# A change to a kernel

A Trainium2 kernel in raw Bass. Each change is traced through the code before it is run; then its result is given, and at the end why.

## The inputs

From the reference program:

~~~python
D_MODEL = 1024
BATCH = 1
SEQ = 512
DEPTH = 1
DEC_BATCH = 8
DEC_SEQ = 4
PAST_LEN = 1024
PAGE_SIZE = 128
HEAD_DIM = 64
N_HEADS = 8
KV_HEADS = 2
HPG = N_HEADS // KV_HEADS
ATTN_WIDTH = N_HEADS * HEAD_DIM
KV_WIDTH = KV_HEADS * HEAD_DIM
ROT_DIM = HEAD_DIM // 4
ROT_HALF = ROT_DIM // 2
ROPE_THETA = 500000.0
CMP_BLOCK = 32
CMP_STRIDE = 16
CMP_HIDDEN = 128
SEL_BLOCK = 64
TOP_N = 16
N_INIT_BLOCKS = 1
N_LOCAL_BLOCKS = 2
WINDOW = 512
QBLK = 128
GMLP_GROUPS = 4
CHUNK = 128
GMLP_GROUP_WIDTH = 128
GMLP_WIDTH = GMLP_GROUPS * GMLP_GROUP_WIDTH
N_BRANCH = 2
IN_WIDTH = ATTN_WIDTH + 6 * KV_WIDTH + 3 * N_HEADS + ATTN_WIDTH + 3 * GMLP_WIDTH + N_BRANCH * D_MODEL
NEG = -1e30
BIG = 1e30
EPS = 1e-6
kernel_name = 'nsa_gmlp_gated_hybrid_step'
~~~

The reference program's inputs, by name, type and shape:

~~~text
x_prompt: float32 [1, 512, 1024]
x_sample: float32 [8, 4, 1024]
cache_k_cmp: float32 [1, 80, 128, 2, 64]
cache_v_cmp: float32 [1, 80, 128, 2, 64]
cache_k_sel: float32 [1, 80, 128, 2, 64]
cache_v_sel: float32 [1, 80, 128, 2, 64]
cache_k_win: float32 [1, 8, 512, 2, 64]
cache_v_win: float32 [1, 8, 512, 2, 64]
page_table: int32 [8, 8]
norm_g: float32 [1, 1024]
w_in: float32 [1, 1024, 5400]
cmp_k_w1: float32 [1, 2048, 128]
cmp_k_b1: float32 [1, 128]
cmp_k_w2: float32 [1, 128, 64]
cmp_k_b2: float32 [1, 64]
cmp_v_w1: float32 [1, 2048, 128]
cmp_v_b1: float32 [1, 128]
cmp_v_w2: float32 [1, 128, 64]
cmp_v_b2: float32 [1, 64]
v_norm_g: float32 [1, 512]
v_norm_b: float32 [1, 512]
w_spatial: float32 [1, 4, 128, 128]
b_spatial: float32 [1, 4, 128]
w_pa: float32 [1, 512, 1024]
w_pb: float32 [1, 512, 1024]
w_o: float32 [1, 1024, 1024]
final_g: float32 [1024]
~~~

## The kernel

This version passes the check below. Parts that the changes do not touch are left out, as marked.

~~~python
from contextlib import ExitStack
import numpy as np
import concourse.bass as bass
from concourse import mybir
F32 = mybir.dt.float32
F32R = mybir.dt.float32r
I32 = mybir.dt.int32
U32 = mybir.dt.uint32
ALU = mybir.AluOpType
ACT = mybir.ActivationFunctionType
AX = mybir.AxisListType.X
P = 128
D = 1024
KD = D // P
TP, NB, TQ = 512, 8, 4
TS = NB * TQ
T = TP + TS
NT = TP // P
HALF = T // 2
G, J, H, DH = 2, 4, 8, 64
PAST, PAGE = 1024, 128
NCS = (PAST + TQ - 32) // 16 + 1
NCP = (TP - 32) // 16 + 1
NSEL = PAST // 64 + 1
QB = 4
NQ = NB // QB
NEG = -1e30
EPS = 1e-6
SCALE = DH ** -0.5
ROT = 16
# ... lines 31 to 42 left out
NRAW = 3
# ... lines 44 to 50 left out
NC_CONST = _layout([("ident", 128), ("causal", 512), ("cos_tok", 5 * ROT), ("sin_tok", 5 * ROT), ("cos_blk", NCS),
# ... lines 52 to 54 left out
def constants():
# ... lines 56 to 81 left out
    tok = np.arange(TS)
# ... lines 83 to 90 left out
    cs, ss = np.arange(NCS)[:, None] * 16, np.arange(NSEL)[None] * 64
# ... lines 92 to 104 left out
N_PARAM = _params([("norm_g", D), ("v_g", 512), ("v_b", 512), ("b_sp", 512), ("w2k", DH), ("w2kr", DH), ("w2v", DH),
                   ("b1k", 1), ("b1v", 1), ("b2k", 1), ("b2kr", 1), ("b2v", P)])
def plan():
    order, groups = [], []
    for s, (name, kind, _, _) in enumerate(SLOTS):
# ... lines 110 to 113 left out
    state = {"n": 0}
    def main(count):
        for _ in range(count):
            if state["n"] >= len(groups):
                return
            g = groups[state["n"]]
            order.append(g)
            state["n"] += 1
            first = next(n for n, x in enumerate(groups) if x[1] == g[1])
# ... lines 123 to 132 stand in the diff
    main(3)
    order += [("kT", 0)]
    main(2)
    order += [("rope", 1), ("gates",)]
    main(3)
    order += [("kT", 1), ("kTs",), ("wbd",)]
    main(3)
# ... lines 140 to 156 stand in the diff
        for b in range(QB * q, QB * q + QB):
            order += [("qkT", b)]
            main(1)
            order += [("qkS", b)]
# ... lines 161 to 192 stand in the diff
    pending = None
    for n in range(4):
        for d in range(4):
            for hf in range(2):
                order.append(("main", "wp", n, d, hf))
                if pending:
                    order.append(pending)
                    pending = None
                if n % 2:
                    pending = ("mlo", n // 2 * 4 + d, hf)
# ... lines 203 to 217 left out
ORDER, UNITS = plan()
# ... lines 219 to 224 left out
def t_uses(s):
    kind = s[0]
    if kind == "hT":
        return ["dve", "dve"]
    if kind in ("wsT", "wbd", "kT", "kTs", "qTs", "gr", "sp", "s_turn", "s_imp", "s_out", "cs"):
# ... lines 230 to 234 left out
    if kind == "qkT":
        return ["act", "dve", "act"]
    if kind == "s_pv":
# ... lines 238 to 244 stand in the diff
for _s in ORDER:
    T_AT[_s] = len(T_USE)
    T_USE += t_uses(_s)
RING = 3
LOADS = [(w, b) for w in ("kc", "vc") for b in list(range(NB)) + ["p"]] + \
        [(w, b) for b in range(NB) for w in ("ks", "kw")]
# ... lines 251 to 268 stand in the diff
    return max(n for n, x in enumerate(MAIN) if x[1] == sl) + 1
def hid_count(c):
    return [0, 2, 4, 5, 7, 9, 10][c]
# ... lines 272 to 274 left out
def nsa_gmlp_layer(nc, x_p, x_s, ck_cmp, cv_cmp, ck_sel, cv_sel, ck_win, cv_win, pages, w_in, w1k, w1v, w_sp,
# ... lines 276 to 279 left out
    with ctx:
        def sb(name, shape, dt=F32):
            return ctx.enter_context(nc.sbuf_tensor(name, shape, dt))
        def sem(name):
            return ctx.enter_context(nc.semaphore(name))
# ... lines 285 to 287 left out
        v_tok = sb("v_tok", [P, 2, NT + 1, P])
# ... lines 289 to 291 left out
        za = sb("za", [P, 4, T])
        cst = sb("cst", [P, NC_CONST])
        prm = sb("prm", [P, N_PARAM])
# ... lines 295 to 297 left out
        vc = sb("vc", [NCS, NB, P])
        kcp = sb("kcp", [P, G, NCP])
        vcp = sb("vcp", [NCP, P])
# ... lines 301 to 306 left out
        st = sb("st", [P, 128])
# ... lines 308 to 311 left out
        rows_sb = sb("rows_sb", [P, NB], U32)
        U = sb("U", [P, 13824])
        def cs(name, rows=P):
            return cst[0:rows, CONSTS[name][0]:CONSTS[name][1]]
        def pm(name, rows=P):
            return prm[0:rows, PARAMS[name][0]:PARAMS[name][1]]
        ident = cs("ident")
        penalty = penalty_sb[:, :]
        x_in = U[:, 0:5120].rearrange("p (i c) -> p i c", i=5)
        junk = U[:, 5120:6144]
        kq = U[:, 0:5120].rearrange("p (i c) -> p i c", i=5)
        vg = U[:, 5120:7680].rearrange("p (i c) -> p i c", i=5)
# ... lines 324 to 330 stand in the diff
        t1, t2 = U[:, 7680:7680 + 252], U[:, 7936:7936 + 252]
        rt = U[:, 13312:13824]
        vs = U[:, 0:4096].rearrange("p (b s d) -> p b s d", b=QB, s=8)
# ... lines 334 to 338 left out
        ps = U[:, 11264:12928]
        SEL, WIN, CMP = 0, 1056, 1600
        pb = U[:, 0:4096].rearrange("p (b j k) -> p b j k", b=2, j=J)
        ptb = U[:, 4096:6144].rearrange("p (r n) -> p r n", r=NPT)
# ... lines 343 to 345 left out
            n = 3 + 8 * b + d
            return sig[:, n if n < 16 else n - 16, :]
        wp = U[:, 0:4096].rearrange("p (r k c) -> p r k c", r=2, k=4)
# ... lines 349 to 355 stand in the diff
        v_loaded, wp_loaded = sem("v_loaded"), [sem("wp_loaded0"), sem("wp_loaded1")]
        xr_loaded, out_done, cmp_out = sem("xr_loaded"), sem("out_done"), sem("cmp_out")
        win_out, y_out = sem("win_out"), sem("y_out")
        rows_ready, ws_masked, rope_step = sem("rows_ready"), sem("ws_masked"), sem("rope_step")
        pads_zero, st_ready, mix_fn, pv_part, pt_used = (sem("pads_zero"), sem("st_ready"), sem("mix_fn"), sem("pv_part"),
                                                         sem("pt_used"))
        ssq_ready, root_in, root_done, h_ready = sem("ssq_ready"), sem("root_in"), sem("root_done"), sem("h_ready")
        hi_done, lo_done = sem("hi_done"), sem("lo_done")
        hT_hi, hT_lo = sem("hT_hi"), sem("hT_lo")
        main_done, main_act, main_dve = sem("main_done"), sem("main_act"), sem("main_dve")
        t_done, t_act, t_dve = sem("t_done"), sem("t_act"), sem("t_dve")
        gl_tanh, gate_ready = sem("gl_tanh"), sem("gate_ready")
# ... lines 368 to 374 stand in the diff
        s_bias, s_cexp, s_cp, s_pj, s_bias2, s_exp, s_p = (sem("s_bias"), sem("s_cexp"), sem("s_cp"), sem("s_pj"),
                                                           sem("s_bias2"), sem("s_exp"), sem("s_p"))
        o_done, o_row_ready, o_free = sem("o_done"), sem("o_row_ready"), sem("o_free")
        c_in, c_exp, c_p = sem("c_in"), sem("c_exp"), sem("c_p")
        p_scored, p_bias, p_masked, p_exp, p_scaled = (sem("p_scored"), sem("p_bias"), sem("p_masked"), sem("p_exp"),
                                                       sem("p_scaled"))
        mix_ready = sem("mix_ready")
        m_sum, m_hi, m_lo = sem("m_sum"), sem("m_hi"), sem("m_lo")
        f_ssq, f_ms, f_root, f_out = sem("f_ssq"), sem("f_ms"), sem("f_root"), sem("f_out")
        dve_step, act_step = sem("dve_step"), sem("act_step")
# ... lines 385 to 395 left out
        def wait_evacuated(eng, t):
            e = T_USE[t]
            eng.wait_ge(t_act if e == "act" else t_dve, count(T_USE, t + 1, e))
# ... lines 399 to 408 left out
        def tok(i):
            return slice(i * P, (i + 1) * P) if i < NT else slice(TP, T)
        def n_sp(i):
            return P if i < NT else TS
        def split_parts(sl, hf, r, w):
            ks = slice(4 * hf, 4 * hf + 4)
            hi, lo, x = w_hi[:, sl % 2, ks, 0:w], w_lo[:, sl % 2, ks, 0:w], raw[:, r, :, 0:w]
            if not SLOTS[sl][0].startswith("ZA"):
                return [(hi, lo, x)]
# ... lines 418 to 423 stand in the diff
        wo_dram = w_o.rearrange("(k p) n -> p k n", p=P)
        block = ctx.enter_context(nc.Block())
        @block.sync
        def _(sp):
            def load_raw(r):
                s, hf = divmod(r, 2)
                if s >= len(SLOTS):
                    return
                name, kind, c0, w = SLOTS[s]
                if r >= NRAW:
                    sp.wait_ge(lo_done, r - NRAW + 1)
                dst = raw[:, r % NRAW, :, 0:w]
                ks = slice(4 * hf, 4 * hf + 4)
                if name.startswith("ZA"):
                    n = int(name[2])
                    for g in range(G):
                        a = c0 + g * 256 + n * 128
                        sp.dma_start(raw[:, r % NRAW, :, g * 128:g * 128 + 128],
                                     w_dram[:, ks, a:a + 128]).then_inc(raw_loaded[r % NRAW], 16)
                elif kind == "wo":
# ... lines 444 to 456 stand in the diff
            n_win = 0
# ... lines 458 to 464 stand in the diff
                    sp.dma_start(w1_at[1], w1v.rearrange("(j p) n -> p j n", p=P)).then_inc(w1_loaded[1], 16)
                elif s[0] == "xt" and s[2] == 0 and s[1] % 3 < 2:
                    for b in range(2 * n_win, 2 * n_win + 2):
                        sp.dma_start(sk_win[b, 0:512 - TQ, :], ck_win[b, TQ:512, :]).then_inc(win_out, 16)
                        sp.dma_start(sv_win[b, 0:512 - TQ, :], cv_win[b, TQ:512, :]).then_inc(win_out, 16)
# ... lines 470 to 504 left out
        def _(pool):
# ... lines 506 to 537 left out
                pool.dma_start(dst_p.rearrange("(i p) c -> p i c", p=P), src_p).then_inc(done, 16)
                pool.dma_start(dst_s, src_s).then_inc(out_done, 16)
# ... lines 540 to 549 stand in the diff
                    pool.dma_start(ring[0:64, n % RING, :], src.rearrange("(m r) c -> m (r c)", r=8)).then_inc(done, 16)
                elif w == "kw":
                    pool.dma_start(ring[:, n % RING, 0:512], ck_win[b].rearrange("(m r) c -> m (r c)", r=4)).then_inc(done, 16)
                else:
                    src = {"kc": ck_cmp, "vc": cv_cmp, "ks": ck_sel}[w]
                    pool.indirect_dma_start(slot, None, src, bass.IndirectOffsetOnAxis(rows_sb[:, b:b + 1], 0)).then_inc(done, 16)
            loaded = [0]
            def load_upto(n):
                while loaded[0] < min(n, len(LOADS)):
                    load(loaded[0])
                    loaded[0] += 1
            new_rows = lambda d: d[:, 512 - TQ:512, :]
            for s in ORDER:
# ... lines 563 to 568 left out
                elif s[0] == "rope":
                    if s[1] < 2:
# ... lines 571 to 576 left out
                        else:
                            store(pk_win, new_rows(sk_win), kq[:, 0:NT, c0:c0 + 128], kq[0:TS, NT, c0:c0 + 128], out_done)
                            store(pv_win, new_rows(sv_win), v_tok[:, 1, 0:NT, :], v_tok[0:TS, 1, NT, :], out_done)
# ... lines 580 to 633 stand in the diff
                    act.wait_ge(raw_loaded[r % NRAW], raw_count(r))
                    if sl >= 2:
                        act.wait_ge(main_done, slot_used(sl - 2))
# ... lines 637 to 646 left out
                elif kind == "main" and s[1] != "wp":
# ... lines 648 to 653 left out
                    if mk == "tm":
                        i = s[2]
                        r = n_sp(i)
                        src = m[0:P, :] if i < NT else m[96:128, :]
# ... lines 658 to 687 left out
                elif kind == "gates":
                    wait_main_read(act, last_of("C0"))
                    nc.scalar.activation(gate[:, 0:NT, :], gate[:, 0:NT, :], ACT.Tanh, scale=0.5)
                    nc.scalar.activation(gate[0:TS, NT, :], gate[0:TS, NT, :], ACT.Tanh, scale=0.5).then_inc(gl_tanh, 1)
                elif kind == "qT":
# ... lines 693 to 712 stand in the diff
                    if c:
                        act.wait_ge(kc_done, c)
                    else:
                        act.wait_ge(rope_step, ROPE_STEPS[2])
                    if c % 3 < 2:
                        for g in range(G):
                            act.wait_ge(hid_sum, hid_count(c) + g + 1)
                            nc.scalar.activation(hid[:, g, :], S[g][:, 0:252], ACT.Gelu_apprx_tanh, bias=b1).then_inc(hid_ready, 1)
# ... lines 721 to 732 left out
                elif kind == "s_max":
                    q = s[1]
                    act.wait_ge(s_bias, q + 1)
                    nc.scalar.activation(ps[:, CMP:CMP + NCS], O[:, 0:NCS], ACT.Exp, bias=st[:, 31:32], scale=SCALE,
                                         accum_out=st[:, 32:33]).then_inc(s_cexp, 1)
                elif kind == "s_exp":
                    q = s[1]
                    act.wait_ge(s_bias2, q + 1)
                    nc.scalar.activation(ps[:, 0:1056], ps[:, 0:1056], ACT.Exp, bias=st[:, 46:47], scale=SCALE,
                                         accum_out=st[:, 48:49])
                    nc.scalar.activation(ps[:, WIN:WIN + 512], S[2][:, :], ACT.Exp, bias=st[:, 47:48], scale=SCALE,
                                         accum_out=st[:, 49:50])
                    nc.scalar.activation(ps[:, WIN + 512:WIN + 544], ps[:, WIN + 512:WIN + 544], ACT.Exp, bias=st[:, 47:48],
                                         scale=SCALE, accum_out=st[:, 50:51]).then_inc(s_exp, 1)
                elif kind == "s_pv":
                    for k in (1, 3):
                        act.wait_ge(t_done, t + k + 1)
                        dst = ptr[1]
                        if k == 3:
                            act.wait_ge(pv_part, 2 * s[1] + 1)
                        nc.scalar.copy(dst, TB[(t + k) % 2][:, :]).then_inc(t_act, 1)
# ... lines 754 to 756 left out
                elif kind in ("ct", "pt") and T_AT[s] < len(T_USE) and t_uses(s) == ["act"]:
                    act.wait_ge(t_done, t + 1)
                    r = PT_AT[s]
                    if r >= NPT:
# ... lines 761 to 767 stand in the diff
                    m = 80 + 20 * (u % 2)
                    for j in range(J):
                        ins = nc.scalar.activation(pb[:, u % 2, j, 0:n], pb[:, u % 2, j, 0:n], ACT.Exp, bias=st[:, m + 4 + j:m + 5 + j],
                                                   scale=SCALE, accum_out=st[:, m + 8 + j:m + 9 + j])
                    ins.then_inc(p_exp, 1)
                elif kind == "main" and s[1] == "wp" and s[2] % 2:
# ... lines 774 to 777 left out
                    nc.scalar.copy(h_hi[:, n // 2 * 4 + d, c], sig_at(0, n // 2 * 4 + d)[:, c]).then_inc(m_hi, 1)
                elif kind == "fin":
                    i = s[1]
                    k = [4, 0, 1, 2, 3].index(i)
                    r = slice(0, P) if i < NT else slice(96, 128)
# ... lines 783 to 789 stand in the diff
            steps = [0]
            def seq(ins):
# ... lines 792 to 813 stand in the diff
                    dve.wait_ge(hi_done, r + 1)
                    for hi, lo, x in split_parts(sl, hf, r % NRAW, w):
# ... lines 816 to 857 left out
                elif kind == "gr":
# ... lines 859 to 863 left out
                    v.tensor_reduce(gate_row[:, :, :], tmp[:, 0, 0:48].rearrange("p (q r h) -> p q r h", q=NQ, r=3), AX, ALU.add)\
                        .then_inc(t_dve, 1)
                elif kind == "ln":
                    for i in range(NT + 1):
# ... lines 868 to 870 left out
                        seq(v.bn_stats(st[0:r, 100:106], vg[0:r, i, :]))
                        seq(v.bn_aggr(st[0:r, 106:108], st[0:r, 100:106]))
# ... lines 873 to 880 stand in the diff
                        seq(v.tensor_scalar(x, x, st[0:r, 15 + i:16 + i], st[0:r, 25 + i:26 + i], ALU.subtract, ALU.mult))
                        seq(v.tensor_tensor(x, x, pm("v_g", r), ALU.mult))
                        v.tensor_tensor(x, x, pm("v_b", r), ALU.add).then_inc(vn_ready, 1)
                elif kind == "sp":
                    i = s[1]
                    dve.wait_ge(t_done, t + 1)
                    if i < NT:
                        v.tensor_tensor(sg[:, :, tok(i)], TB[t % 2][:, :].rearrange("p (g n) -> p g n", g=4),
                                        pm("b_sp").rearrange("p (g n) -> p g n", g=4), ALU.add).then_inc(t_dve, 1)
# ... lines 890 to 895 left out
                elif kind == "main" and s[1] != "wp" and SLOTS[s[1]][0][0] in "UZ":
# ... lines 897 to 906 left out
                    else:
# ... lines 908 to 911 left out
                        else:
                            v.scalar_tensor_tensor(f, f, 1.0, M[n % 2][:, 0:HALF], ALU.add, ALU.mult).then_inc(main_dve, 1)
                            wait_main_read(dve, s)
                            v.scalar_tensor_tensor(sg[:, tile, c], sg[:, tile, c], 0.5, f, ALU.mult, ALU.mult).then_inc(mix_fn, 1)
                elif kind == "xt" and T_USE[t] == "dve":
                    c, n = s[1], s[2]
                    dve.wait_ge(t_done, t + 1)
                    if n == 0 and c:
                        dve.wait_ge(hid_sum, hid_count(c))
# ... lines 921 to 932 stand in the diff
                    if c < 3:
                        nb, nn = (QB, NCS) if c < 2 else (1, NCP)
# ... lines 935 to 938 left out
                        if c < 2:
                            v.tensor_tensor(kcT[:, QB * c:QB * c + QB, :], t1.rearrange("p (b n) -> p b n", b=QB),
                                            t2.rearrange("p (b n) -> p b n", b=QB), ALU.add).then_inc(kc_ready, 1)
# ... lines 942 to 1007 left out
                elif kind == "s_pv":
                    q = s[1]
                    dve.wait_ge(t_done, t + 1)
                    tb = TB[t % 2]
# ... lines 1012 to 1054 left out
                elif kind in ("ct", "pt") and t_uses(s) == ["dve"]:
# ... lines 1056 to 1059 left out
                    rows = NCP if kind == "ct" else P
# ... lines 1061 to 1113 left out
                elif kind == "main" and SLOTS[s[1]][1] == "wo":
# ... lines 1115 to 1120 left out
                    v.scalar_tensor_tensor(x, M[n % 2][r, 0:256], 0.5, x, ALU.mult, ALU.add).then_inc(main_dve, 1)
                elif kind == "fin":
                    i = s[1]
                    k = [4, 0, 1, 2, 3].index(i)
                    r = slice(0, P) if i < NT else slice(96, 128)
# ... lines 1126 to 1132 stand in the diff
        def _(pe):
            mm = nc.tensor.matmul
            def passes(out, lhs, rhs, n):
# ... lines 1136 to 1139 left out
            for s in ORDER:
                kind = s[0]
                t = T_AT[s]
                tb = TB[t % 2]
                if kind in ("xt",) or t_uses(s):
                    wait_t_bank(pe, t)
                if kind == "hT":
                    i = s[1]
# ... lines 1148 to 1154 stand in the diff
                        for k in range(4):
                            kk = 4 * hf + k
                            ins = pe.transpose(TB[(t + hf) % 2][:, k * n:(k + 1) * n], x_in[0:n, i, kk * P:(kk + 1) * P], ident[0:n, 0:n])
                        ins.then_inc(t_done, 1)
                elif kind == "wsT":
                    pe.wait_ge(ws_masked, 1)
                    for g in range(4):
                        ins = pe.transpose(tb[:, g * P:(g + 1) * P], ws_raw[:, g, :], ident)
# ... lines 1163 to 1168 stand in the diff
                    pe.wait_ge(rope_step, ROPE_STEPS[s[1]])
                    for i in range(NT):
# ... lines 1171 to 1176 left out
                elif kind in ("qT", "qTs"):
# ... lines 1178 to 1180 left out
                    for j in range(J):
                        src = kq[0:n, i, 512 + j * P:512 + (j + 1) * P]
# ... lines 1183 to 1189 left out
                elif kind == "main":
# ... lines 1191 to 1206 left out
                    sl = s[1]
                    name, mk, _, w = SLOTS[sl]
                    pe.wait_ge(lo_done, 2 * sl + 2)
# ... lines 1210 to 1217 stand in the diff
                        ins = passes(out[:, 0:w], lambda a, k: hx[a][:, k, c], lambda b, k: wx[b][:, sl % 2, k, 0:w], KD)
                    else:
                        a_, hf = s[2], s[3]
# ... lines 1221 to 1223 left out
                elif kind == "sp":
# ... lines 1225 to 1227 left out
                    if i == NT:
                        wait_evacuated(pe, T_AT[("wbd",)])
                    for g in range(4):
                        w = wsT[:, g, :] if i < NT else w_bd[:, g, :]
                        ins = mm(tb[:, g * n:(g + 1) * n], vg[0:n, i, g * P:(g + 1) * P], w, start=True, stop=True)
                    ins.then_inc(t_done, 1)
# ... lines 1234 to 1248 stand in the diff
                    w, cc = part(c)
                    w1 = w1_at[c // 3]
                    pe.wait_ge(w1_loaded[c // 3], 16)
                    for k in range(8 if cc < 2 else 1):
                        if k >= (6 if cc < 2 else 0):
                            wait_evacuated(pe, T_AT[("xt", c, k)])
# ... lines 1255 to 1287 left out
                elif kind == "qkT":
                    b = s[1]
                    for k in range(3):
                        ld = LOAD_AT[("ks" if k < 2 else "kw", b)]
# ... lines 1292 to 1325 left out
                elif kind == "s_pv":
# ... lines 1327 to 1345 left out
                    for k in range(1, 4):
# ... lines 1347 to 1349 left out
                        src = (None, ptr[1], ptr[0], ptr[1])[k]
# ... lines 1351 to 1356 left out
                elif kind == "s_out":
                    pe.wait_ge(o_row_ready, s[1] + 1)
                    pe.transpose(tb[:, 0:P], o_row[:, :], ident).then_inc(t_done, 1)
                elif kind == "cs":
                    i = s[1]
                    if i == 0:
                        wait_evacuated(pe, T_AT[("qT", NT - 1)])
                        wait_evacuated(pe, T_AT[("kT", 1)])
                    for j in range(J):
                        ins = mm(tb[:, j * 2 * NCP:(j + 1) * 2 * NCP].rearrange("p (g n) -> p g n", g=G), qT[:, j, tok(i)], kcp[:, :, :], start=True, stop=True)
                    ins.then_inc(t_done, 1)
# ... lines 1368 to 1381 stand in the diff
                    i, g, y = UNITS[u]
                    n = (i + 1) * P
                    for j in range(J):
# ... lines 1385 to 1387 left out
                        if k == 0:
                            pe.wait_ge(s_exp, NQ)
                        mm(S[k % 3][:, 0:n], qT[:, j, tok(i)], k_pad[:, y, g, 0:n], start=True, stop=True).then_inc(p_scored, 1)
# ... lines 1391 to 1408 stand in the diff
def kernel(x_prompt, x_sample, cache_k_cmp, cache_v_cmp, cache_k_sel, cache_v_sel, cache_k_win, cache_v_win, page_table,
           norm_g, w_in, cmp_k_w1, cmp_k_b1, cmp_k_w2, cmp_k_b2, cmp_v_w1, cmp_v_b1, cmp_v_w2, cmp_v_b2,
           v_norm_g, v_norm_b, w_spatial, b_spatial, w_pa, w_pb, w_o, final_g):
# ... lines 1412 to 1414 left out
    def rows(a, n=P):
# ... lines 1416 to 1420 left out
    params = np.zeros((P, N_PARAM), np.float32)
# ... lines 1422 to 1438 left out
    for name, a in given:
        a = np.ascontiguousarray(a)
        arrays["in_" + name] = a
        args.append(nc.dram_tensor("in_" + name, a.shape, mybir.dt.from_np(a.dtype), kind="ExternalInput").ap())
# ... lines 1443 to 1452 left out
~~~

## The check

Each version is built for the chip and then run in the instruction-level simulator with its race detector on. The run must end, and the outputs must be finite and agree with the reference within bounds. A version can fail by a data race, a semaphore race, a deadlock, NaN or inf, wrong values, a read of memory that it has not written, or a refusal by the build. The simulator fills memory that was never written with NaN and refuses most reads of bytes that still belong to an earlier tile.

## Change 1, to the kernel above

~~~diff
--- before.py
+++ after.py
@@ -123,10 +123,15 @@
             at = state["n"] - 1 - first
             if g[1] >= 1 and at < 2:
                 order.append(("split", g[1] + 1, at))
-    order += [("norm",), ("split", 0, 0), ("split", 0, 1)]
-    order += [("hT", i) for i in range(NT + 1)]
-    order += [("split", 1, 0), ("split", 1, 1)]
-    main(5)
+    order += [("norm", 0), ("split", 0, 0), ("hT", 0), ("split", 0, 1), ("norm", 1)]
+    for i in range(NT + 1):
+        main(1)
+        if i < NT:
+            order += [("hT", i + 1)]
+        if i + 2 <= NT:
+            order += [("norm", i + 2)]
+        if i < 2:
+            order += [("split", 1, i)]
     order += [("out_cmp",), ("wsT",)]
     main(5)
     order += [("rope", 0)]
@@ -140,17 +145,24 @@
     order += [("gr",)]
     main(4)
     order += [("rope", 2)]
-    main(4)
+    main(3)
     order += [("qT", i) for i in range(NT)] + [("qTs",)]
-    main(6)
     for c in range(6):
-        if c == 0:
-            order += [("xt", c, n) for n in range(8)] + [("ln",), ("hid", c)]
-            order += [("sp", i) for i in range(NT + 1)]
-        else:
-            order += [("xt", c, n) for n in range(8 if c % 3 < 2 else 1)] + [("kc", c - 1)]
+        for n in range(8 if c % 3 < 2 else 1):
+            order += [("xt", c, n)]
+            if n % 2:
+                if c == 3 and n == 3:
+                    order += [("sp", i) for i in range(NT + 1)] + [("load_w1v",)]
+                main(0 if n == 1 and c % 3 == 0 else 1)
+                if c == 1 and n == 7:
+                    order += [("ln",)]
+            if c and n == (1 if c % 3 < 2 else 0):
+                order += [("kc", c - 1)]
+        if c == 2:
+            order += [("lnr",), ("ln2",)]
+        if c == 5:
             main(1)
-            order += [("hid", c)]
+        order += [("hid", c)]
     main(1)
     order += [("kc", 5)]
     for q in range(NQ):
@@ -161,32 +173,54 @@
         order += [("s_max", q)]
         main(1)
         order += [("s_turn", q)]
-        main(1 if q == 0 else 0)
+        main(1)
         order += [("s_imp", q)]
-        main(2 - q)
+        main(1)
         order += [("s_exp", q)]
-        main(2 - q)
+        main(1 - q)
         order += [("s_scale", q)]
-        main(1 - q)
         order += [("s_pv", q), ("s_out", q)]
-    assert state["n"] == 59
+    assert state["n"] <= 59
+    main(59 - state["n"])
     units = [(i, g, y) for i in range(NT) for g in range(G) for y in range(2)]
     limit = 35 + 8 + 16 + 16 + 10
+    pending = []
+    def products(keep):
+        while len(pending) > keep:
+            order.append(pending.pop(0))
+    def turn_unit(u):
+        for kt in range(units[u][0] + 1):
+            order.append(("pt", u, kt))
+            pending.append(("pp", u, kt))
+            products(2)
+    order += [("cs", 0)]
     for u, (i, g, y) in enumerate(units):
-        if g == 0 and y == 0:
-            order += [("cs", i)]
+        n = u % 4
         order += [("ps", u)]
+        if u:
+            order += [("pn", u - 1)]
+        else:
+            main(1)
+            order += [("cn", 0)]
         main(min(1, limit - state["n"]))
+        if n == 1:
+            order += [("cv", i, 0), ("cv", i, 1)]
         if u:
-            order += [("pt", u - 1, kt) for kt in range(units[u - 1][0] + 2)]
-        if g == 0 and y == 0:
+            turn_unit(u - 1)
+        if n == 0:
+            order += [("ct", i, 0), ("ct", i, 1)]
+        order += [("px", u)]
+        if n == 0:
+            products(0)
             order += [("oz", i - 1)] if i else []
-            order += [("cn", i)]
-        order += [("pn", u)]
-        main(min(1, limit - state["n"]))
-        if g == 0 and y == 0:
-            order += [("ct", i, 0), ("ct", i, 1)]
-    order += [("pt", len(units) - 1, kt) for kt in range(NT + 1)]
+        if n == 1 and i < NT - 1:
+            order += [("cs", i + 1)]
+        if n == 3 and i < NT - 1:
+            order += [("cn", i + 1)]
+    order += [("pn", len(units) - 1)]
+    main(min(1, limit - state["n"]))
+    turn_unit(len(units) - 1)
+    products(0)
     order += [("oz", NT - 1)]
     main(len(groups))
     order += [("load_wp", 0), ("load_wp", 1)]
@@ -238,7 +272,7 @@
         return ["dve", "act", "dve", "act"]
     if kind == "ct":
         return ["act" if s[2] else "dve"]
-    if kind == "pt" and s[2] <= UNITS[s[1]][0]:
+    if kind == "pt":
         return ["act" if (s[1] + s[2]) % 2 else "dve"]
     return []
 T_USE, T_AT = [], {}
@@ -251,18 +285,17 @@
 LOAD_AT = {x: n for n, x in enumerate(LOADS)}
 PT_AT = {}
 for _s in ORDER:
-    if _s[0] == "ct" or (_s[0] == "pt" and _s[2] <= UNITS[_s[1]][0]):
+    if _s[0] in ("ct", "pt"):
         PT_AT[_s] = len(PT_AT)
 NPT = 4
 def part(c):
     return ("kc" if c < 3 else "vc"), c % 3
-def packed_used(n):
-    w, b = LOADS[n]
+def load_freed(n):
+    w, b = LOADS[n - RING]
+    if w in ("ks", "kw"):
+        return T_AT[("qkT", b)] + (2 if w == "ks" else 3)
     c = (0 if w == "kc" else 3) + (2 if b == "p" else b // QB)
     return T_AT[("xt", c, 0 if b == "p" else 2 * (b % QB) + 1)] + 1
-def load_freed(n):
-    w, b = LOADS[n - RING]
-    return T_AT[("qkT", b)] + (2 if w == "ks" else 3)
 def raw_count(r):
     return sum(32 if SLOTS[n // 2][0].startswith("ZA") else 16 for n in range(r % NRAW, r + 1, NRAW))
 def slot_used(sl):
@@ -324,7 +357,6 @@
         ws_raw = U[:, 7680:8192].rearrange("p (g s) -> p g s", g=4)
         ring = U[:, 8192:11264].rearrange("p (r c) -> p r c", r=RING)
         w1_at = [U[:, 11264:13312].rearrange("p (j n) -> p j n", j=16), U[:, 4096:6144].rearrange("p (j n) -> p j n", j=16)]
-        packed = za[:, :, :].rearrange("p j t -> p (j t)")[:, 0:2048].rearrange("p (r c) -> p r c", r=2)
         xt = U[:, 0:4096].rearrange("p (q g m) -> p q g m", q=4, g=G)
         xtp = U[:, 0:512].rearrange("p (q g m) -> p q g m", q=4, g=G)
         hid = U[:, 13312:13312 + 504].rearrange("p (g n) -> p g n", g=G)
@@ -349,7 +381,9 @@
         xr = U[:, 0:5120].rearrange("p (i c) -> p i c", i=5)
         bank = [ctx.enter_context(nc.psum_tensor(n, [P, 512], F32)) for n in ("m0", "m1", "t0", "t1", "s0", "s1", "s2", "o")]
         M, TB, S, O = bank[0:2], bank[2:4], bank[4:7], bank[7]
-        x_loaded, const_loaded, small_loaded = sem("x_loaded"), sem("const_loaded"), sem("small_loaded")
+        x_loaded = [sem(f"x_loaded{n}") for n in range(NT + 1)]
+        norm_g_loaded, ident_loaded, const_loaded, small_loaded = (sem("norm_g_loaded"), sem("ident_loaded"),
+                                                                   sem("const_loaded"), sem("small_loaded"))
         raw_loaded = [sem(f"raw_loaded{n}") for n in range(NRAW)]
         w1_loaded = [sem("w1k_loaded"), sem("w1v_loaded")]
         ring_loaded = [sem(f"ring_loaded{n}") for n in range(RING)]
@@ -368,7 +402,6 @@
         var_ready, std_ready, vn_ready = sem("var_ready"), sem("std_ready"), sem("vn_ready")
         wsT_ready, kT_ready, new_ready, qbd_ready = sem("wsT_ready"), sem("kT_ready"), sem("new_ready"), sem("qbd_ready")
         wbd_ready = sem("wbd_ready")
-        repacked = sem("repacked")
         hid_sum, hid_ready, kc_done, kc_ready = sem("hid_sum"), sem("hid_ready"), sem("kc_done"), sem("kc_ready")
         act_fn = sem("act_fn")
         qk_done = sem("qk_done")
@@ -418,6 +451,13 @@
             xs = x.rearrange("p k (g j d) -> p k g j d", g=G, j=2)
             return [(*(a[:, :, j * P:(j + 1) * P].rearrange("p k (g d) -> p k g d", g=G) for a in (hi, lo)), xs[:, :, :, j, :])
                     for j in range(2)]
+        def xt_parts(c, n, tb):
+            if c % 3 == 2:
+                return [(xtp[64 * r:64 * r + 64, :, g, :], tb[64 * g:64 * g + 64, 256 * r:256 * r + 256].rearrange("p (q m) -> p q m", q=4))
+                        for r in range(2) for g in range(G)]
+            b, r = divmod(n, 2)
+            return [(xt[64 * r:64 * r + 64, :, g, b * P:(b + 1) * P], tb[64 * g:64 * g + 64, :].rearrange("p (q m) -> p q m", q=4))
+                    for g in range(G)]
         def last_of(name):
             return ("main", SLOT[name], NT, 0)
         w_dram = w_in.rearrange("(k p) n -> p k n", p=P)
@@ -444,13 +484,20 @@
                     sp.dma_start(dst, wo_dram[:, ks, c0:c0 + w]).then_inc(raw_loaded[r % NRAW], 16)
                 else:
                     sp.dma_start(dst, w_dram[:, ks, c0:c0 + w]).then_inc(raw_loaded[r % NRAW], 16)
-            for i in range(NT):
-                sp.dma_start(x_in[:, i, :], x_p[tok(i), :]).then_inc(x_loaded, 16)
-            sp.dma_start(x_in[0:TS, NT, :], x_s).then_inc(x_loaded, 16)
-            sp.dma_start(prm[:, 0:N_PARAM], params).then_inc(const_loaded, 16)
-            sp.dma_start(cst[:, :], consts).then_inc(const_loaded, 16)
-            for r in range(NRAW):
-                load_raw(r)
+            def load_x(i):
+                sp.dma_start(x_in[0:n_sp(i), i, :], x_p[tok(i), :] if i < NT else x_s).then_inc(x_loaded[i], 16)
+            load_x(0)
+            sp.dma_start(pm("norm_g"), params[:, 0:D]).then_inc(norm_g_loaded, 16)
+            sp.dma_start(ident, consts[:, 0:P]).then_inc(ident_loaded, 16)
+            load_raw(0)
+            load_raw(1)
+            load_x(1)
+            load_x(2)
+            load_raw(2)
+            load_x(3)
+            load_x(4)
+            sp.dma_start(prm[:, D:N_PARAM], params[:, D:N_PARAM]).then_inc(const_loaded, 16)
+            sp.dma_start(cst[:, P:NC_CONST], consts[:, P:NC_CONST]).then_inc(const_loaded, 16)
             sp.dma_start(pages_sb[:, :], pages).then_inc(small_loaded, 16)
             sp.dma_start(ws_raw, w_sp).then_inc(small_loaded, 16)
             sp.dma_start(w1_at[0], w1k.rearrange("(j p) n -> p j n", p=P)).then_inc(w1_loaded[0], 16)
@@ -458,7 +505,7 @@
             for s in ORDER:
                 if s[0] == "split":
                     load_raw(2 * s[1] + s[2] + NRAW)
-                elif s == ("hid", 0):
+                elif s == ("load_w1v",):
                     sp.wait_ge(vn_ready, NT + 1)
                     sp.wait_ge(t_done, T_AT[("sp", NT)] + 1)
                     sp.wait_ge(out_done, 16 * N_OUT)
@@ -540,10 +587,9 @@
             def load(n):
                 w, b = LOADS[n]
                 if n >= RING:
-                    if LOADS[n - RING][0] in ("kc", "vc"):
-                        pool.wait_ge(repacked, n - RING + 1)
-                    else:
-                        pool.wait_ge(t_done, load_freed(n))
+                    pool.wait_ge(t_done, load_freed(n))
+                if (w, b) == ("kc", "p"):
+                    pool.wait_ge(cmp_out, 32)
                 slot, done = ring[:, n % RING, :], ring_loaded[n % RING]
                 if b == "p":
                     src = pk_cmp if w == "kc" else pv_cmp
@@ -580,54 +626,42 @@
                     else:
                         wait_main_read(pool, last_of("A1"))
                         rope_all(512, H)
-                elif s == ("ln",):
+                elif s == ("ln2",):
                     pool.wait_ge(vn_ready, NT + 1)
                     pool.dma_start(s_chunk, vg[0:TS, NT, :]).then_inc(out_done, 16)
                 elif s[0] == "xt" and s[2] % 2 == 0:
                     w, c = part(s[1])
-                    n = LOAD_AT[(w, "p" if c == 2 else c * QB + s[2] // 2)]
-                    if n == 0:
-                        pool.wait_ge(cmp_out, 32)
-                    rows = P if c < 2 else 64
-                    pool.wait_ge(ring_loaded[n % RING], 16 * (n // RING + 1))
-                    if n >= 2:
-                        pool.wait_ge(t_done, packed_used(n - 2))
-                    for g in range(G):
-                        ins = pool.tensor_copy(packed[0:rows, n % 2, :].rearrange("p (q g r d) -> p q g r d", q=4, g=G, r=2)[:, :, g],
-                                               ring[0:rows, n % RING, :].rearrange("p (q r g d) -> p q r g d", q=4, r=2, g=G)[:, :, :, g, :])
-                    ins.then_inc(repacked, 1)
-                    load_upto(n + RING + 1)
+                    load_upto(LOAD_AT[(w, "p" if c == 2 else c * QB + s[2] // 2)] + RING + 1)
                 elif s[0] == "qkT":
                     b = s[1]
-                    if b % QB == 0:
-                        if b == 0:
-                            pool.wait_ge(hid_sum, 10)
-                            pool.wait_ge(kc_done, 6)
-                            pool.wait_ge(kc_ready, 6)
-                        else:
-                            pool.wait_ge(o_done, b // QB)
-                        for n in range(QB):
-                            pool.indirect_dma_start(U[:, n * 1024:n * 1024 + 1024], None, cv_sel,
-                                                    bass.IndirectOffsetOnAxis(rows_sb[:, b + n:b + n + 1], 0)).then_inc(v_loaded, 16)
-                            pool.dma_start(U[:, 4096 + n * 512:4608 + n * 512],
-                                           cv_win[b + n].rearrange("(m r) c -> m (r c)", r=4)).then_inc(v_loaded, 16)
                     load_upto(LOAD_AT[("ks", b)] + RING + 1)
+                    if b == 0:
+                        pool.wait_ge(hid_sum, 10)
+                        pool.wait_ge(kc_done, 6)
+                        pool.wait_ge(kc_ready, 6)
+                    elif b == QB:
+                        pool.wait_ge(o_done, 1)
+                    n = b % QB
+                    pool.indirect_dma_start(U[:, n * 1024:n * 1024 + 1024], None, cv_sel,
+                                            bass.IndirectOffsetOnAxis(rows_sb[:, b:b + 1], 0)).then_inc(v_loaded, 16)
+                    pool.dma_start(U[:, 4096 + n * 512:4608 + n * 512], cv_win[b].rearrange("(m r) c -> m (r c)", r=4)).then_inc(v_loaded, 16)
         @block.scalar
         def _(act):
             for s in ORDER:
                 kind = s[0]
                 t = T_AT[s]
                 if kind == "norm":
-                    act.wait_ge(x_loaded, 16 * 5)
-                    act.wait_ge(st_ready, 1)
-                    for i in range(NT + 1):
-                        r = n_sp(i)
-                        if i:
-                            act.wait_ge(ssq_ready, i)
-                        nc.scalar.activation(junk[0:r, :], x_in[0:r, i, :], ACT.Square,
-                                             accum_out=st[0:r, i:i + 1]).then_inc(ssq_ready, 1)
-                    act.wait_ge(root_in, 1)
-                    nc.scalar.activation(st[:, 5:10], st[:, 5:10], ACT.Sqrt).then_inc(root_done, 1)
+                    i = s[1]
+                    r = n_sp(i)
+                    act.wait_ge(x_loaded[i], 16)
+                    if i == 0:
+                        act.wait_ge(st_ready, 1)
+                    if i:
+                        act.wait_ge(ssq_ready, i)
+                    nc.scalar.activation(junk[0:r, :], x_in[0:r, i, :], ACT.Square,
+                                         accum_out=st[0:r, i:i + 1]).then_inc(ssq_ready, 1)
+                    act.wait_ge(root_in, i + 1)
+                    nc.scalar.activation(st[0:r, 10 + i:11 + i], st[0:r, 5 + i:6 + i], ACT.Sqrt).then_inc(root_done, 1)
                 elif kind == "split":
                     _, sl, hf = s
                     r, w = 2 * sl + hf, SLOTS[sl][3]
@@ -693,20 +727,20 @@
                     i = s[1]
                     act.wait_ge(t_done, t + 1)
                     nc.scalar.copy(qT[:, :, tok(i)], TB[t % 2][:, :].rearrange("p (j n) -> p j n", j=J)).then_inc(t_act, 1)
-                elif kind == "ln":
+                elif kind == "lnr":
                     act.wait_ge(var_ready, 1)
-                    nc.scalar.activation(st[:, 20:25], st[:, 20:25], ACT.Sqrt).then_inc(std_ready, 1)
+                    nc.scalar.activation(st[:, 25:30], st[:, 20:25], ACT.Sqrt).then_inc(std_ready, 1)
                 elif kind == "xt" and T_USE[t] == "act":
                     c, n = s[1], s[2]
                     act.wait_ge(t_done, t + 1)
-                    b, g = divmod(n, 2)
                     if n == 1 and c:
                         act.wait_ge(hid_sum, hid_count(c))
                     if n == 1 and c == 0:
                         act.wait_ge(out_done, 16 * (N_OUT - 1))
                         act.wait_ge(cmp_out, 32)
-                    nc.scalar.copy(xt[:, :, g, b * P:(b + 1) * P],
-                                   TB[t % 2][:, :].rearrange("p (q m) -> p q m", q=4)).then_inc(t_act, 1)
+                    for dst, src in xt_parts(c, n, TB[t % 2]):
+                        ins = nc.scalar.copy(dst, src)
+                    ins.then_inc(t_act, 1)
                 elif kind == "hid":
                     c = s[1]
                     b1 = pm("b1k" if c < 3 else "b1v")
@@ -761,7 +795,7 @@
                         act.wait_ge(pt_used, r - NPT + 1)
                     rows = NCP if kind == "ct" else P
                     nc.scalar.copy(ptb[0:rows, r % NPT, :], TB[t % 2][0:rows, :]).then_inc(t_act, 1)
-                elif kind == "ps":
+                elif kind == "px":
                     u = s[1]
                     n = (UNITS[u][0] + 1) * P
                     act.wait_ge(p_bias, u + 1)
@@ -783,7 +817,7 @@
                     wait_main_read(act, ("main", SLOT["WO3"], i, 0))
                     nc.scalar.activation(U[r, 5120:6144], xr[r, i, :], ACT.Square, accum_out=st[r, i:i + 1]).then_inc(f_ssq, 1)
                     act.wait_ge(f_ms, k + 1)
-                    nc.scalar.activation(st[r, 5 + i:6 + i], st[r, 5 + i:6 + i], ACT.Sqrt).then_inc(f_root, 1)
+                    nc.scalar.activation(st[r, 10 + i:11 + i], st[r, 5 + i:6 + i], ACT.Sqrt).then_inc(f_root, 1)
         @block.vector
         def _(dve):
             v = nc.vector
@@ -792,22 +826,31 @@
                 steps[0] += 1
                 ins.then_inc(dve_step, 1)
                 dve.wait_ge(dve_step, steps[0])
+            def inverse_root(root, x, a):
+                seq(v.reciprocal(root, root))
+                seq(v.tensor_tensor(a, root, root, ALU.mult))
+                seq(v.tensor_tensor(a, a, x, ALU.mult))
+                seq(v.tensor_scalar(a, a, -0.5, 1.5, ALU.mult, ALU.add))
+                seq(v.tensor_tensor(root, root, a, ALU.mult))
             for s in ORDER:
                 kind = s[0]
                 t = T_AT[s]
                 if kind == "norm":
-                    v.memset(st[:, 0:30], 1.0).then_inc(st_ready, 1)
+                    i = s[1]
+                    r = n_sp(i)
+                    if i == 0:
+                        v.memset(st[:, 0:30], 1.0).then_inc(st_ready, 1)
+                        dve.wait_ge(norm_g_loaded, 16)
+                    dve.wait_ge(ssq_ready, i + 1)
+                    v.tensor_scalar(st[0:r, 5 + i:6 + i], st[0:r, i:i + 1], 1.0 / D, EPS, ALU.mult, ALU.add).then_inc(root_in, 1)
+                    dve.wait_ge(root_done, i + 1)
+                    inverse_root(st[0:r, 10 + i:11 + i], st[0:r, 5 + i:6 + i], st[0:r, 120:121])
+                    v.scalar_tensor_tensor(x_in[0:r, i, :], x_in[0:r, i, :], st[0:r, 10 + i:11 + i], pm("norm_g", r),
+                                           ALU.mult, ALU.mult).then_inc(h_ready, 1)
+                elif kind == "out_cmp":
                     dve.wait_ge(small_loaded, 32)
                     dve.wait_ge(const_loaded, 32)
                     v.tensor_scalar(rows_sb[:, :], pages_sb[:, :], 16.0, cs("group_mod"), ALU.mult, ALU.add).then_inc(rows_ready, 1)
-                    dve.wait_ge(ssq_ready, NT + 1)
-                    v.tensor_scalar(st[:, 5:10], st[:, 0:5], 1.0 / D, EPS, ALU.mult, ALU.add).then_inc(root_in, 1)
-                    dve.wait_ge(root_done, 1)
-                    seq(v.reciprocal(st[:, 10:15], st[:, 5:10]))
-                    for i in range(NT + 1):
-                        r = n_sp(i)
-                        v.scalar_tensor_tensor(x_in[0:r, i, :], x_in[0:r, i, :], st[0:r, 10 + i:11 + i], pm("norm_g", r),
-                                               ALU.mult, ALU.mult).then_inc(h_ready, 1)
                 elif kind == "split":
                     _, sl, hf = s
                     r, w = 2 * sl + hf, SLOTS[sl][3]
@@ -873,8 +916,9 @@
                         seq(v.tensor_copy(st[0:r, 15 + i:16 + i], st[0:r, 106:107]))
                         ins = v.tensor_scalar(st[0:r, 20 + i:21 + i], st[0:r, 107:108], EPS, None, ALU.add)
                     ins.then_inc(var_ready, 1)
+                elif kind == "ln2":
                     dve.wait_ge(std_ready, 1)
-                    seq(v.reciprocal(st[:, 25:30], st[:, 20:25]))
+                    inverse_root(st[:, 25:30], st[:, 20:25], st[:, 120:125])
                     for i in range(NT + 1):
                         r = n_sp(i)
                         x = vg[0:r, i, :]
@@ -921,12 +965,9 @@
                     if c == 0 and n == 0:
                         dve.wait_ge(out_done, 16 * (N_OUT - 1))
                         dve.wait_ge(cmp_out, 32)
-                    if c % 3 == 2:
-                        v.tensor_copy(U[:, 0:512], TB[t % 2][:, :]).then_inc(t_dve, 1)
-                    else:
-                        b, g = divmod(n, 2)
-                        v.tensor_copy(xt[:, :, g, b * P:(b + 1) * P],
-                                      TB[t % 2][:, :].rearrange("p (q m) -> p q m", q=4)).then_inc(t_dve, 1)
+                    for dst, src in xt_parts(c, n, TB[t % 2]):
+                        ins = v.tensor_copy(dst, src)
+                    ins.then_inc(t_dve, 1)
                 elif kind == "kc":
                     c = s[1]
                     dve.wait_ge(kc_done, c + 1)
@@ -1126,7 +1167,7 @@
                     dve.wait_ge(f_ssq, k + 1)
                     v.tensor_scalar(st[r, 5 + i:6 + i], st[r, i:i + 1], 1.0 / D, EPS, ALU.mult, ALU.add).then_inc(f_ms, 1)
                     dve.wait_ge(f_root, k + 1)
-                    seq(v.reciprocal(st[r, 10 + i:11 + i], st[r, 5 + i:6 + i]))
+                    inverse_root(st[r, 10 + i:11 + i], st[r, 5 + i:6 + i], st[r, 120:121])
                     v.scalar_tensor_tensor(xr[r, i, :], xr[r, i, :], st[r, 10 + i:11 + i], pm("norm_g")[r], ALU.mult, ALU.mult)\
                         .then_inc(f_out, 1)
         @block.tensor
@@ -1148,7 +1189,7 @@
                     n = n_sp(i)
                     pe.wait_ge(h_ready, i + 1)
                     if i == 0:
-                        pe.wait_ge(const_loaded, 32)
+                        pe.wait_ge(ident_loaded, 16)
                     for hf in range(2):
                         if hf:
                             wait_t_bank(pe, t + hf)
@@ -1163,6 +1204,7 @@
                     ins.then_inc(t_done, 1)
                 elif kind == "wbd":
                     wait_evacuated(pe, T_AT[("wsT",)])
+                    pe.wait_ge(const_loaded, 32)
                     mm(tb[0:TS, 0:16].rearrange("p (g t) -> p g t", g=4), cs("repeat4", TQ), wsT[0:TQ, :, 0:TQ], start=True, stop=True)\
                         .then_inc(t_done, 1)
                 elif kind == "kT":
@@ -1210,8 +1252,8 @@
                     hx, wx = (h_hi, h_lo), (w_hi, w_lo)
                     if mk in ("tm", "wo"):
                         i = s[2]
-                        if s == ("main", 0, 0, 0):
-                            pe.wait_ge(t_dve, 10)
+                        if sl == 0:
+                            wait_evacuated(pe, T_AT[("hT", i)] + 1)
                         if mk == "wo":
                             pe.wait_ge(m_lo, 16)
                         c = tok(i) if i < NT else slice(T - P, T)
@@ -1234,15 +1276,17 @@
                 elif kind == "xt":
                     c, n = s[1], s[2]
                     w, cc = part(c)
-                    b, g = divmod(n, 2)
+                    b, r = divmod(n, 2)
                     ld = LOAD_AT[(w, "p" if cc == 2 else cc * QB + b)]
-                    pe.wait_ge(repacked, ld + 1)
+                    pe.wait_ge(ring_loaded[ld % RING], 16 * (ld // RING + 1))
+                    x = ring[:, ld % RING, :]
                     if cc < 2:
                         for q in range(4):
-                            ins = pe.transpose(tb[:, q * P:(q + 1) * P], packed[:, ld % 2, (2 * q + g) * P:(2 * q + g + 1) * P], ident)
+                            ins = pe.transpose(tb[:, q * P:(q + 1) * P], x[:, (2 * q + r) * P:(2 * q + r + 1) * P], ident)
                     else:
                         for k in range(8):
-                            ins = pe.transpose(tb[:, k * 64:k * 64 + 64], packed[0:64, ld % 2, k * P:(k + 1) * P], ident[0:64, 0:64])
+                            r, q = divmod(k, 4)
+                            ins = pe.transpose(tb[:, k * 64:k * 64 + 64], x[0:64, (2 * q + r) * P:(2 * q + r + 1) * P], ident[0:64, 0:64])
                     ins.then_inc(t_done, 1)
                 elif kind == "hid":
                     c = s[1]
@@ -1368,14 +1412,16 @@
                 elif kind == "ct":
                     i, g = s[1], s[2]
                     pe.wait_ge(c_p, i + 1)
-                    if g == 0 and i:
-                        pe.wait_ge(mix_ready, i)
                     for j in range(J):
                         c0 = (j * G + g) * NCP
                         ins = pe.transpose(tb[0:NCP, j * P:(j + 1) * P], cp[:, c0:c0 + NCP], ident)
                     ins.then_inc(t_done, 1)
-                    wait_evacuated(pe, t)
-                    mm(O[64 * g:64 * g + 64, :], vcp[:, g * DH:(g + 1) * DH], ptb[0:NCP, PT_AT[s] % NPT, :], start=True, stop=False,
+                elif kind == "cv":
+                    i, g = s[1], s[2]
+                    if g == 0 and i:
+                        pe.wait_ge(mix_ready, i)
+                    wait_evacuated(pe, T_AT[("ct", i, g)])
+                    mm(O[64 * g:64 * g + 64, :], vcp[:, g * DH:(g + 1) * DH], ptb[0:NCP, PT_AT[("ct", i, g)] % NPT, :], start=True, stop=False,
                        skip_group_check=True).then_inc(pt_used, 1)
                 elif kind == "ps":
                     u = s[1]
@@ -1391,18 +1437,17 @@
                 elif kind == "pt":
                     u, kt = s[1], s[2]
                     i, g, y = UNITS[u]
-                    if kt <= i:
-                        if kt == 0:
-                            pe.wait_ge(p_scaled, u + 1)
-                        for j in range(J):
-                            ins = pe.transpose(tb[:, j * P:(j + 1) * P], pb[:, u % 2, j, kt * P:(kt + 1) * P], ident)
-                        ins.then_inc(t_done, 1)
-                    if kt:
-                        k = kt - 1
-                        wait_evacuated(pe, T_AT[("pt", u, k)])
-                        ins = mm(O[64 * g:64 * g + 64, :], v_tok[:, y, k, g * DH:(g + 1) * DH], ptb[:, PT_AT[("pt", u, k)] % NPT, :],
-                                 start=False, stop=(y == 1 and k == i), skip_group_check=True)
-                        ins.then_inc(pt_used, 1)
+                    if kt == 0:
+                        pe.wait_ge(p_scaled, u + 1)
+                    for j in range(J):
+                        ins = pe.transpose(tb[:, j * P:(j + 1) * P], pb[:, u % 2, j, kt * P:(kt + 1) * P], ident)
+                    ins.then_inc(t_done, 1)
+                elif kind == "pp":
+                    u, k = s[1], s[2]
+                    i, g, y = UNITS[u]
+                    wait_evacuated(pe, T_AT[("pt", u, k)])
+                    mm(O[64 * g:64 * g + 64, :], v_tok[:, y, k, g * DH:(g + 1) * DH], ptb[:, PT_AT[("pt", u, k)] % NPT, :],
+                       start=False, stop=(y == 1 and k == i), skip_group_check=True).then_inc(pt_used, 1)
 OUTS = [("y_p", (TP, D)), ("y_s", (TS, D)), ("pk_cmp", (TP, P)), ("pv_cmp", (TP, P)), ("pk_sel", (TP, P)),
         ("pv_sel", (TP, P)), ("pk_win", (TP, P)), ("pv_win", (TP, P)), ("sk_cmp", (TS, P)), ("sv_cmp", (TS, P)),
         ("sk_sel", (TS, P)), ("sv_sel", (TS, P)), ("sk_win", (NB, 512, P)), ("sv_win", (NB, 512, P)), ("s_chunk", (TS, 512))]
~~~

### Trace

1. Hunks in order.
- plan: `norm` becomes one step per tile, interleaved with `hT`, `split` and slot-0 mains.
- Later mains are redistributed. `sp` moves to c=3, n=3. `ln` splits into `ln`, `lnr`, `ln2`. `load_w1v` is new.
- Prompt part: `cs` and `cn` run early, exp moves to `px`, products to `pp` and `cv`.
- t_uses, PT_AT and load_freed change. `packed` and `repacked` go.
- Semaphores: per-tile x_loaded, norm_g_loaded, ident_loaded. `xt_parts` is new.
- sync: loads reordered, prm and cst loaded in two pieces each.
- pool: ring slots freed by t_done, v loads issued per b.
- scalar and vector: norm per tile, root into st 10+i, `inverse_root` with scratch st 120:125, cross-partition xt copies.
- tensor: xt reads `ring`, slot-0 mains wait per hT, `cv` and `pp` are separate.

2. Start-up order. The list is norm0, split00, hT0, split01, norm1, main(0,0), hT1, norm2, split(1,0), main(0,1), and so on. The last trip is only main(0,4). Can main(0,0) stick? PE needs lo_done 2, from both slot-0 splits, and `wait_evacuated(pe, T_AT[("hT", i)] + 1)`. Vector has both earlier in its own order. main(0,4) reads `slice(T - P, T)`, columns 416 to 543, thus tiles 3 and 4; waiting on hT 4 covers 3 because t_dve counts in order.

3. kq and x_in share U[:, 0:5120] with the same row layout. Does an early main overwrite x_in? main(0,i) can write only row i of kq, and its product follows PE's transposes of x_in row i. The evacuation waits for that product, so row i has been read. Rows i+1 onward are untouched. `junk` is at 5120:6144, where vg arrives only much later.

4. Norm chain, i=0: memset and st_ready; scalar squares after x_loaded[0]; vector waits ssq_ready 1, writes st 5, root_in 1; scalar waits 1, writes st 10, root_done 1. Vector then runs `inverse_root`, each step through `seq`. With x=st5 and root=1/sqrt(x), root times (1.5 - 0.5·root²·x) is the right Newton step. i=2 waits ssq_ready 3, root_in 3, root_done 3; i=4 uses 32 rows. x has one semaphore per tile. Scratch column 120 fits in 128 columns, clear of 100:108.

5. Constants. norm_g is first in the parameters and ident first in the constants, so the slices 0:D and 0:P match. PE waits ident_loaded at hT 0. Vector waits const_loaded 32 at out_cmp, and PE waits 32 at wbd. Scalar's b1 at hid comes after hid_sum from PE, which has passed wbd. Pool's rope reads the cosines: rows_ready follows const_loaded, but pool's wait for it stands in left-out lines. An indirect load that uses rows_sb needs that wait; where it sits relative to rope 0 is not visible.

6. Main counts. 5+5=10, 13, 15, 18, 21, 25 at rope 2, 28 before qT. c=0 adds 0+1+1+1 for 31, c=1 adds 4 for 35, then `ln`. The old `ln` also stood at 35, so vg is complete. c=2 adds none. c=3, n=1 adds none; at n=3 `sp` precedes main 36, so the mains that multiply into sg still come after it. c=3 ends at 38, c=4 at 42, c=5 at 42+1 (n=1) and more: that loop needs a correction.

7. Correction: part 5 has c%3=2, so only n=0, and `if c == 5: main(1)` gives 43. One more makes 44. The qkT mains add 8 in all; q=0 adds 1+1+1+1 and q=1 adds 3. 44+8+7=59, so `assert state["n"] <= 59` holds and the following main adds zero. At s_pv 0 the count is 44+4+4=52; the old one was 41+4+1+1+2+2+1=52. Nothing that sample attention could need is later.

8. LayerNorm and w1v. Vector's `ln` gives var_ready 1; `lnr` writes st 25:30 from 20:25, all initialised by the memset; `ln2` waits std_ready. Pool stores s_chunk at ln2 after vn_ready 5. Sync at load_w1v waits vn_ready, the last sp's t_done and all out_done. These need nothing that sync issues later. U 4096:6144 overlaps kq and vg, and both are finished by those waits. hid 3 is later in the order.

9. xt values. A ring row holds eight tokens of (g d). Transposing block 2q+r gives partition 64g+d. xt_parts puts tb[64g+d, q, m] at xt[64r+d, q, g, m], which is what packed (r d) blocks gave. In part 2, k=4r+q lands at 64k=256r+64q, matching `256 * r:256 * r + 256`. Is the copy legal? Starts are 0 or 64 with 64 partitions, fp32, vector or scalar reading PSUM and writing SBUF; one tensor input each. Only the last copy increments, on a queue that is in order on its engine. Overwrite of the previous part: vector n=0 and scalar n=1 both wait hid_sum; part 2 writes both halves after hid_sum 4.

10. Ring. Load 3 waits xt(0,1); load 8 (kc p) waits xt(1,3) and cmp_out 32; load 20 waits xt(5,0), whose data is load 17, already issued. At qkT 0 load 21 waits T_AT+2, which PE reaches without the v data. b=3 issues its loads after PE's qkT 3, before s_pv 0 needs them. At b=4 pool waits o_done 1, so group 1 cannot fill group 0's v_loaded count, nor overwrite its values. PE checks ring_loaded[ld%3] at 16·(ld//3+1), and the next increment on it needs the slot freed.

11. Prompt ptb slots. PT order around n=0: pts of u-1, ct0, ct1, then pts of u. PE use order: pps of u-1 (flushed by products(0)), cv0, cv1, pps of u. The orders agree, so pt_used counts the right slot. Worst case: two pending pp plus ct0 and ct1 is four, NPT=4, so the wait for item r-4 is already satisfied by PE.

12. O bank. `cv` g=0 waits mix_ready i; oz(i-1) comes after the flush, ahead in order. start=True on O[64g:64g+64] clears only its own quadrants, and pps follow both cvs. First use: PE has passed o_row_ready for q=1.

13. pb and cp. ps(u) rewrites pb[u%2] after p_scored; PE issued the u-2 transposes before those matmuls and the Trainium skill (tensor engine page) says matmuls complete in program order. Vector pn(u-1) waits p_exp from px(u-1), earlier on scalar; pt(u-1) then waits p_scaled. cs(i+1) follows ct(i), and vector's wait on its t_done proves cp was read. Whether oz(i) reads anything that cn(i+1) rewrites is in left-out lines.

14. The fin stage: root at st 10+i, x at 5+i, scratch 120, on rows 96:128 for the samples; f_root orders scalar's write.

15. Weighing. No certain fault was met. The riskiest new access is PE's direct read of `ring`, closed by `pool.wait_ge(t_done, load_freed(n))` and the ring_loaded wait. Residual doubt is on pool's constants and the hidden cn and oz bodies. The forecast is a pass.

Verdict before the run: it passes the check (chance of passing: 84 in 100).

### Result

The version passed the check.

## Why change 1 passed

A near version failed with a data race:

~~~text
RaceCondition: Single-core race (core 0)
WRITE(st) without proper synchronization with prior op WRITE(st) which is DVE instruction #1, but this WRITE is only synchronized with DVE instructions through #0.
Prior Instruction I-1255 : DVE Memset out=[dt.float32@st_set:[[128, 128], [1, 30]]] mode=Const constant=1065353216  update:S[dve_step]++1
Current Instruction I-469 : ACT Activation wait:S[x_loaded0]>=16 out=[dt.float32@U_set+5120:[[13824, 128], [1, 1024]], dt.float32@st_set:[[128, 128], [1, 1]]] in=[dt.float32@U_set:[[13824, 128], [1, 1024]], 0, 1, 0] func=ActivationFunctionType.Square  update:S[ssq_ready]++1
~~~

From that version to this one:

~~~diff
--- before.py
+++ after.py
@@ -152,16 +152,17 @@
             order += [("xt", c, n)]
             if n % 2:
-                if c == 1 and n == 7:
+                if c == 3 and n == 3:
                     order += [("sp", i) for i in range(NT + 1)] + [("load_w1v",)]
                 main(0 if n == 1 and c % 3 == 0 else 1)
-                if c == 1 and n == 1:
+                if c == 1 and n == 7:
                     order += [("ln",)]
-                if c == 1 and n == 3:
-                    order += [("lnr",), ("ln2",)]
             if c and n == (1 if c % 3 < 2 else 0):
                 order += [("kc", c - 1)]
-        if c % 3 == 2:
+        if c == 2:
+            order += [("lnr",), ("ln2",)]
+        if c == 5:
             main(1)
         order += [("hid", c)]
+    main(1)
     order += [("kc", 5)]
     for q in range(NQ):
@@ -654,4 +655,6 @@
                     r = n_sp(i)
                     act.wait_ge(x_loaded[i], 16)
+                    if i == 0:
+                        act.wait_ge(st_ready, 1)
                     if i:
                         act.wait_ge(ssq_ready, i)
@@ -837,5 +840,5 @@
                     r = n_sp(i)
                     if i == 0:
-                        seq(v.memset(st[:, 0:30], 1.0))
+                        v.memset(st[:, 0:30], 1.0).then_inc(st_ready, 1)
                         dve.wait_ge(norm_g_loaded, 16)
                     dve.wait_ge(ssq_ready, i + 1)
~~~

The place that the near version broke is the start of the per-tile norm. `v.memset(st[:, 0:30], 1.0)` on Vector covers column 0, which Scalar's first Square writes through `accum_out=st[0:r, i:i + 1]`. Scalar otherwise waits only for `x_loaded[0]`, which says nothing about Vector. This version orders the pair: the memset carries `.then_inc(st_ready, 1)`, and Scalar runs `act.wait_ge(st_ready, 1)` at i=0.

The near version had `seq(v.memset(st[:, 0:30], 1.0))` and no `st_ready` wait. `seq` increments `dve_step` and makes only Vector wait for it. The message names this pair: DVE Memset I-1255, updating `dve_step`, and ACT Activation I-469, waiting only for `x_loaded0`. A late memset could replace the sum of squares with 1.0; that effect is not run.

One wait is enough. Later tiles come after Scalar's `act.wait_ge(root_in, i + 1)` for tile 0, and Vector raises `root_in` only after its own `ssq_ready` wait, which Scalar's first Square meets after the memset. The rule, from the message and from the Trainium skill's overview of independent engines, is that two engines touching the same bytes, at least one of them writing, need a semaphore between them. The ring, ptb and O-bank orderings also passed the detector, which proves nothing about the chip.

The trace in hindsight. The forecast was right. Step 4 came nearest: it lists "memset and st_ready" but says "scalar squares after x_loaded[0]" and never quotes `act.wait_ge(st_ready, 1)`, the line that decides; step 15 ranked the `ring` read as riskiest instead. Step 6 is false at "c=5 at 42+1 (n=1)": part 5 has only n=0, so its single main comes from `if c == 5`, giving 43; step 7 corrects this. Recounted, 28, 35, 38, 42, 44, 52 and 59 hold. The doubts on pool's `rows_ready` wait (step 5) and on `cn` and `oz` (step 13) rested on left-out lines; the pass settles them for the simulator only. Step 13's `p_exp` wait in `pn` is also not printed.

To carry over. When an initialising memset and another engine's first write share bytes of a tile and the start-up is split into steps, check that the other engine itself waits on a semaphore that shows the memset done, such as one the memset raises; a wait by the memset's own engine alone orders nothing for the other.
